# A change to a kernel

A Trainium2 kernel in Tile. Each change is traced through the code before it is run; then its result is given, and at the end why.

## The inputs

From the reference program:

~~~python
D_MODEL = 1024
BATCH = 1
SEQ = 1024
DEPTH = 2
HEAD_DIM = 64
N_HEADS = 4
GROUP_W = N_HEADS * HEAD_DIM
N_GROUPS = 4
D_MIX = N_GROUPS * GROUP_W
ROPE_THETA = 10000.0
ATT_BLOCK = 128
NEG = -1e30
LN_EPS = 1e-5
A_KV_HEADS = 2
A_WINDOW = 128
B_CONV = 4
B_CHUNK = 128
B_FBIAS_LO = 3.0
B_FBIAS_HI = 6.0
C_CHUNK = 64
C_EPS = 1e-6
CMP_LEN = 32
CMP_STRIDE = 16
SLC_LEN = 64
N_SEL = 8
NSA_WINDOW = 512
SLC_QBLOCK = 32
FORCE_SCORE = 1e6
DN_ALPHA = (2.0 * DEPTH) ** 0.25
DN_BETA = (8.0 * DEPTH) ** -0.25
SPLITS = (
    ('a_q', GROUP_W), ('a_k', A_KV_HEADS * HEAD_DIM), ('a_v', A_KV_HEADS * HEAD_DIM), ('a_z', GROUP_W),
    ('b_qk', 2 * GROUP_W), ('b_v', GROUP_W), ('b_if', 2 * N_HEADS), ('b_o', GROUP_W), ('b_z', GROUP_W),
    ('c_q', GROUP_W), ('c_f', GROUP_W), ('c_i', GROUP_W), ('c_z', GROUP_W),
    ('d_q', GROUP_W), ('d_kv', 6 * HEAD_DIM), ('d_g', 3 * N_HEADS), ('d_z', GROUP_W),
)
N_COLS = sum(size for _, size in SPLITS)
def setup_inputs(seed: int = 0) -> dict:
    key = jax.random.key(seed)
    ks = jax.random.split(key, 17)
    f32 = jnp.float32
    nrm = lambda k, shape, s: s * jax.random.normal(k, shape, f32)
    x = jax.random.normal(ks[0], (BATCH, SEQ, D_MODEL), f32)
    ln0_g = 1.0 + nrm(ks[1], (D_MODEL,), 0.02)
    ln0_b = nrm(ks[2], (D_MODEL,), 0.02)
    w_in = nrm(ks[3], (DEPTH, D_MODEL, N_COLS), D_MODEL ** -0.5)
    off_f = _col_offset('b_if') + N_HEADS
    b_in = nrm(ks[4], (DEPTH, N_COLS), 0.02)
    b_in = b_in.at[:, off_f:off_f + N_HEADS].add(jnp.linspace(B_FBIAS_LO, B_FBIAS_HI, N_HEADS, dtype=f32))
    a_sinks = nrm(ks[5], (DEPTH, N_HEADS), 0.5)
    b_conv_w = nrm(ks[6], (DEPTH, B_CONV, 2 * GROUP_W), B_CONV ** -0.5)
    b_conv_b = nrm(ks[7], (DEPTH, 2 * GROUP_W), 0.02)
    c_lb = nrm(ks[8], (DEPTH, GROUP_W), 0.5)
    c_norm_g = 1.0 + nrm(ks[9], (DEPTH, GROUP_W), 0.02)
    d_cmp_pe = nrm(ks[10], (DEPTH, 2, CMP_LEN, HEAD_DIM), 0.02)
    d_cmp_w1 = nrm(ks[11], (DEPTH, 2, CMP_LEN * HEAD_DIM, HEAD_DIM), (CMP_LEN * HEAD_DIM) ** -0.5)
    d_cmp_w2 = nrm(ks[12], (DEPTH, 2, HEAD_DIM, HEAD_DIM), HEAD_DIM ** -0.5)
    w_out = nrm(ks[13], (DEPTH, D_MIX, D_MODEL), DN_BETA * D_MIX ** -0.5)
    ln_g = 1.0 + nrm(ks[14], (DEPTH, D_MODEL), 0.02)
    ln_b = nrm(ks[15], (DEPTH, D_MODEL), 0.02)
    return {'x': x, 'ln0_g': ln0_g, 'ln0_b': ln0_b, 'w_in': w_in, 'b_in': b_in, 'a_sinks': a_sinks,
            'b_conv_w': b_conv_w, 'b_conv_b': b_conv_b, 'c_lb': c_lb, 'c_norm_g': c_norm_g,
            'd_cmp_pe': d_cmp_pe, 'd_cmp_w1': d_cmp_w1, 'd_cmp_w2': d_cmp_w2, 'w_out': w_out,
            'ln_g': ln_g, 'ln_b': ln_b}
def setup_inputs(seed=0):
    import zlib
    import numpy as np
    out = dict(_drawn_inputs(seed))
    spreads = {}
    factors = {'a_sinks': 8.0,
     'b_conv_b': 8.0,
     'c_lb': 6.222,
     'c_norm_g': 8.0,
     'd_cmp_pe': 8.0,
     'd_cmp_w1': 3.998}
    for name, (base, spread) in spreads.items():
        noise = np.random.default_rng([zlib.crc32(name.encode()), seed]).standard_normal(out[name].shape)
        drawn = base * np.exp(spread * noise) if base else spread * noise
        out[name] = jnp.asarray(drawn.astype(out[name].dtype))
    for name, factor in factors.items():
        out[name] = (out[name] * factor).astype(out[name].dtype)
    return out
~~~

## The kernel

This version passes the check below. Parts that the changes do not touch are left out, as marked.

~~~python
import math
from contextlib import ExitStack
import numpy as np
import concourse.bass as bass
import concourse.tile as tile
from concourse import mybir
from concourse._compat import with_exitstack
F32 = mybir.dt.float32
F32R = mybir.dt.float32r
BF16 = mybir.dt.bfloat16
I8 = mybir.dt.int8
AF = mybir.ActivationFunctionType
OP = mybir.AluOpType
AX = mybir.AxisListType
PSUM = bass.MemoryType.PSUM
T, D, DEPTH = 1024, 1024, 2
NT = T // 128
TH = T // 2
NTH = NT // 2
WB, AB, PB, PTB, PER_TILE = 6, 2, 6, 3, 1
SCALE_ORDER, SCALE_ACT = (1, 0, 3, 2), (1, 3)
HD, NH = 64, 4
NEG = -1e30
LN_EPS = 1e-5
C_EPS = 1e-6
ALPHA = (2.0 * DEPTH) ** 0.25
BIG = 2.0 ** 63
ROPE_THETA = 10000.0
N_CMP = 63
LEVELS = [1, 2, 4, 8, 16, 32, 64]
OFF = {}
# ... lines 32 to 37 left out
N_COLS = _o
def _r(name, a=0, n=None):
    return list(range(OFF[name] + a, OFF[name] + a + n))
def _perm(base):
    return [base + 64 * (2 * g + r) + d for r in range(2) for g in range(2) for d in range(64)]
_kv = OFF['d_kv']
CHUNKS = {
# ... lines 45 to 61 left out
CH_OFF = {}
_o = 0
for _n, _c in CHUNKS.items():
    CH_OFF[_n] = _o
    _o += len(_c)
assert _o == N_COLS
COL_ORDER = [c for v in CHUNKS.values() for c in v]
FEAT = ['dx', 'dz', 'cz', 'cf', 'cq', 'az', 'bz', 'bo', 'bq', 'bk']
FB = {}
# ... lines 71 to 74 left out
N_FB = _o
Y_ROWS = _perm(0) + list(range(256, 768)) + _perm(768)
# ... lines 77 to 80 left out
    lo = np.where(q[None, :] <= q[:, None], 0.0, NEG)
# ... lines 82 to 89 left out
    def tab(pos):
        ang = pos.astype(np.float32)[..., None] * inv
        cs, sn = np.cos(ang).astype(np.float32), np.sin(ang).astype(np.float32)
        return cs, sn
# ... lines 94 to 99 left out
    keep = np.where(forced | (j > cur), 0.0, 1.0)
    add = np.where(j > cur, NEG, np.where(forced, 1e6, 0.0))
# ... lines 102 to 123 left out
def bc(ap, n, axis):
    dims = [list(x) for x in ap.ap]
    dims.insert(1 + axis, [0, n])
    return bass.AP(tensor=ap.tensor, offset=ap.offset, ap=dims)
def raw(ap, off, dims):
    return bass.AP(tensor=ap.tensor, offset=ap.offset + off, ap=[list(ap.ap[0])] + [list(d) for d in dims])
@with_exitstack
def tile_hybrid(ctx, tc, I, out, dbg=None, depth=DEPTH):
    nc = tc.nc
    V, S, G, PE, SY = nc.vector, nc.scalar, nc.gpsimd, nc.tensor, nc.sync
    def f(ap):
        return ap.bitcast(F32)
    const = ctx.enter_context(tc.tile_pool(name="const", bufs=1))
    fix = ctx.enter_context(tc.tile_pool(name="fix", bufs=1))
    wp = ctx.enter_context(tc.tile_pool(name="wp", bufs=2))
    sm = ctx.enter_context(tc.tile_pool(name="sm", bufs=1))
    mp = ctx.enter_context(tc.tile_pool(name="mp", bufs=1))
    pj = ctx.enter_context(tc.tile_pool(name="pj", bufs=2, space=PSUM))
    psS = ctx.enter_context(tc.tile_pool(name="psS", bufs=3, space=PSUM))
    psT = ctx.enter_context(tc.tile_pool(name="psT", bufs=2, space=PSUM))
    dram = ctx.enter_context(tc.tile_pool(name="dram", bufs=2, space=bass.MemoryType.DRAM))
    psO = ctx.enter_context(tc.tile_pool(name="psO", bufs=1, space=PSUM))
    def cload(name, shape, q=SY):
        t_ = const.tile(shape, F32, name=name + "_sb")
        q.dma_start(t_, I[name])
        return t_
    def row_bc(src):
        return bass.AP(tensor=src.tensor, offset=src.offset, ap=[[0, 128], [1, src.shape[-1]]])
    acc = fix.tile([128, NTH, D], F32, tag="acc", name="acc")
    SY.dma_start(acc[:, 0, :], I['x'][0:128, :])
    ident = cload('ident', [128, 128])
    S.preload_act_table_set("natural_log_exp_and_others")
    def norm(x_t, gb, spread=False, dst=None):
        st = sm.tile([128, 2, 6], F32, tag="st", name="st", bufs=2)
        for j in range(2):
            V.bn_stats(out=st[:, j, :], in_=x_t[:, j * 512:(j + 1) * 512])
        mv = sm.tile([128, 2], F32, tag="mv", name="mv", bufs=2)
        V.bn_aggr(out=mv, in_=st)
        ve = sm.tile([128, 4], F32, tag="ve", name="ve", bufs=2)
        V.tensor_scalar(ve[:, 0:1], mv[:, 1:2], LN_EPS, None, op0=OP.add)
        S.activation(out=ve[:, 1:2], in_=ve[:, 0:1], func=AF.Ln)
        S.activation(out=ve[:, 2:3], in_=ve[:, 1:2], func=AF.Exp, scale=-0.5)
        V.tensor_tensor(ve[:, 1:2], ve[:, 2:3], ve[:, 2:3], op=OP.mult)
        V.tensor_tensor(ve[:, 1:2], ve[:, 1:2], ve[:, 0:1], op=OP.mult)
        V.tensor_scalar(ve[:, 1:2], ve[:, 1:2], -0.5, 1.5, op0=OP.mult, op1=OP.add)
        V.tensor_tensor(ve[:, 3:4], ve[:, 1:2], ve[:, 2:3], op=OP.mult)
        if spread:
            V.scalar_tensor_tensor(ve[:, 0:1], mv[:, 0:1], -1.0, ve[:, 3:4], op0=OP.mult, op1=OP.mult)
            S.activation(out=x_t, in_=x_t, func=AF.Identity, scale=ve[:, 3:4], bias=ve[:, 0:1])
            V.tensor_tensor(x_t, x_t, gb[0], op=OP.mult)
            G.tensor_tensor(x_t, x_t, gb[1], op=OP.add)
            return
        for j in range(2 if dst is not None else 1):
            c_ = slice(j * 512, (j + 1) * 512) if dst is not None else slice(0, D)
            V.scalar_tensor_tensor(x_t[:, c_], x_t[:, c_], mv[:, 0:1], gb[0][:, c_], op0=OP.subtract, op1=OP.mult)
            V.scalar_tensor_tensor(x_t[:, c_], x_t[:, c_], ve[:, 3:4], gb[1][:, c_], op0=OP.mult, op1=OP.add)
            if dst is not None:
                (SY if j else S).dma_start(dst[:, c_], x_t[:, c_])
    def load_gb(g, b, tag=None):
        if tag is not None:
            gb2 = mp.tile([128, 2, D], F32, tag=tag, name="gb2")
            gb = [gb2[:, 0, :], gb2[:, 1, :]]
        else:
            gb = [mp.tile([128, D], F32, tag="P", name="gb", bufs=PB) for _ in range(2)]
        SY.dma_start(gb[0], row_bc(g))
        SY.dma_start(gb[1], row_bc(b))
        return gb
    gb0 = load_gb(I['ln0_g'], I['ln0_b'])
    for t in range(1, NTH):
        S.dma_start(acc[:, t, :], I['x'][t * 128:(t + 1) * 128, :])
    cos = cload('cos', [128, NT, 32], S)
    sin = cload('sin', [128, NT, 32], S)
    masks = const.tile([128, 3, 128], F32R, name="masks_r")
    cmask = const.tile([128, NT, 64], F32R, name="cmask_r")
    identr = const.tile([128, 128], F32R, name="ident_r")
    rowok = const.tile([128, 1], F32, name="rowok_sb")
    rope_e = const.tile([32, 2, 64], F32, name="rope_e_sb")
    impk = const.tile([128, NTH, 2, 16], F32, name="impk_sb")
    lvm = const.tile([128, 7, 64], I8, name="lvm_i8")
    sel = const.tile([128, 1024], F32R, name="sel_sb")
    rowsel = const.tile([128, 8], F32, name="rowsel_sb")
    ones = const.tile([128, 128], F32, name="ones")
    G.memset(ones, 1.0)
    c_eps = const.tile([128, 1], F32, name="c_eps")
    G.memset(c_eps, C_EPS)
    G.tensor_copy(identr, ident)
    def load_consts():
        for name, dst in (('masks', masks), ('cmask', cmask), ('lvm', lvm), ('sel', sel)):
            d2 = dst.rearrange("p a b -> p (a b)") if len(dst.shape) == 3 else dst
            n = d2.shape[1]
            m_ = mp.tile([128, 1024], F32, tag="P", name="m_", bufs=PB)
            SY.dma_start(m_[:, :n], I[name] if len(I[name].shape) == 2 else I[name].rearrange("p a b -> p (a b)"))
            G.tensor_copy(d2, m_[:, :n])
        for name, dst in (('rowok', rowok), ('rope_e', rope_e), ('impk', impk), ('rowsel', rowsel)):
            SY.dma_start(dst, I[name])
    hT = {}
    def to_feature(h_t, t):
        for j in range(2):
            ps = pj.tile([128, 512], F32, tag="pj", name="ps_t")
            for i in range(4):
                PE.transpose(ps[:, i * 128:(i + 1) * 128], h_t[:, (4 * j + i) * 128:(4 * j + i + 1) * 128], ident)
            hi = hT['hi'][:, 4 * j:4 * j + 4, t * 128:(t + 1) * 128]
            lo = hT['lo'][:, 4 * j:4 * j + 4, t * 128:(t + 1) * 128]
            p3 = ps.rearrange("p (a b) -> p a b", a=4)
            S.copy(out=hi, in_=p3)
            V.tensor_tensor(lo, p3, f(hi), op=OP.subtract)
    def load_piece(src, n, nk=2, w=None):
        if w is None:
            w = wp.tile([128, 2, 552], F32R, tag="W", name="w_split", bufs=WB)
        wr = wp.tile([128, 552], F32, tag="wraw", name="w_raw", bufs=2)
        hi, lo, raw_ = w[:, 0, :nk * n], w[:, 1, :nk * n], wr[:, :nk * n]
        SY.dma_start(raw_, src)
        S.copy(out=hi, in_=raw_)
        G.tensor_tensor(lo, raw_, f(hi), op=OP.subtract)
        if nk == 1:
            return hi, lo
        return hi.rearrange("p (k n) -> p k n", k=nk), lo.rearrange("p (k n) -> p k n", k=nk)
    def load_in(l, ch):
        n = len(CHUNKS[ch])
        o = 8 * CH_OFF[ch]
        return [load_piece(I['w_in'][l, :, o + 2 * q_ * n:o + 2 * (q_ + 1) * n], n) for q_ in range(4)]
    def proj_tok(l, ch, evac, before=None):
        n = len(CHUNKS[ch])
        W = load_in(l, ch)
        bias = wp.tile([128, 276], F32, tag="bias", name="bias", bufs=1)
        SY.dma_start(bias[:, :n], row_bc(I['b_row'][l, CH_OFF[ch]:CH_OFF[ch] + n]))
        for t in range(NTH):
            if before is not None:
                before(t)
            ps = pj.tile([128, 512], F32, tag="pj", name="ps_p")
            for k in range(8):
                a = hT['hi'][:, k, t * 128:(t + 1) * 128]
                b = hT['lo'][:, k, t * 128:(t + 1) * 128]
                hi, lo = W[k // 2][0][:, k % 2, :], W[k // 2][1][:, k % 2, :]
                PE.matmul(ps[:, :n], a, hi, start=(k == 0), stop=False)
                PE.matmul(ps[:, :n], a, lo, start=False, stop=False)
                PE.matmul(ps[:, :n], b, hi, start=False, stop=(k == 7))
            evac(t, ps[:, :n], bias)
    def proj_feat(l, ch, evac):
        n = len(CHUNKS[ch])
        W = load_in(l, ch)
        for m in range(n // 128):
            ps = pj.tile([128, 512], F32, tag="pj", name="ps_f")
            for k in range(8):
                a = W[k // 2][0][:, k % 2, m * 128:(m + 1) * 128]
                b = W[k // 2][1][:, k % 2, m * 128:(m + 1) * 128]
                x1 = hT['hi'][:, k, :]
                x2 = hT['lo'][:, k, :]
                PE.matmul(ps, a, x1, start=(k == 0), stop=False)
                PE.matmul(ps, a, x2, start=False, stop=False)
                PE.matmul(ps, b, x1, start=False, stop=(k == 7))
            evac(m, ps)
    def sigmoid_to(e, src, nb):
        S.activation(out=e, in_=src, func=AF.Exp, scale=-1.0, bias=nb)
        V.tensor_scalar(e, e, BIG, None, op0=OP.min)
        S.activation(out=e, in_=e, func=AF.Ln, bias=1.0)
        S.activation(out=e, in_=e, func=AF.Exp, scale=-1.0)
    def rope(dst, src, H, ctab, stab, P=128, twice=False):
        t1 = sm.tile([128, 4, 64], F32, tag="rp1", name="rp1")[:P, :H]
        t2 = sm.tile([128, 4, 64], F32, tag="rp2", name="rp2")[:P, :H]
        G.tensor_tensor(t1.rearrange("p h (z d) -> p (h z) d", z=2), src.rearrange("p h (z d) -> p (h z) d", z=2),
                        bc(ctab, 2 * H, 0), op=OP.mult)
        sb = bc(stab, H, 0)
        G.tensor_tensor(t2[:, :, 0:32], src[:, :, 32:64], sb, op=OP.mult)
        G.tensor_tensor(t2[:, :, 32:64], src[:, :, 0:32], sb, op=OP.mult)
        if twice:
            t1, t2 = bc(t1, 2, 1), bc(t2, 2, 1)
        G.tensor_tensor(dst[..., 0:32], t1[..., 0:32], t2[..., 0:32], op=OP.subtract)
        G.tensor_tensor(dst[..., 32:64], t1[..., 32:64], t2[..., 32:64], op=OP.add)
    def stack_k(src, dst, P, w, extra=None):
        H = src.shape[1]
        ps = psT.tile([64, 4, 128], F32, tag="T", name="ps_k")
        for h in range(H):
            PE.transpose(ps[:, h, :P], src[:, h, :], ident[:P, :P])
        S.copy(out=dst[0:64], in_=ps[:, :H, :w])
        if extra is not None:
            S.copy(out=extra, in_=ps[:, 0, :w])
        V.tensor_tensor(dst[64:128], ps[:, :H, :w], f(dst[0:64]), op=OP.subtract)
    def stack_q(q_t):
        ps = psT.tile([128, 512], F32, tag="T", name="ps_q")
        for h in range(NH):
            PE.transpose(ps[:, h * 128:(h + 1) * 128], q_t[:, 128 * h:128 * h + 128], ident)
        A1 = mp.tile([128, 4, 128], F32R, tag="A1", name="A1", bufs=AB)
        A2 = mp.tile([128, 4, 128], F32R, tag="A2", name="A2", bufs=AB)
        a1 = A1.rearrange("p a b -> p (a b)")
        S.activation(out=a1, in_=ps, func=AF.Copy, scale=HD ** -0.5)
        V.scalar_tensor_tensor(A2.rearrange("p a b -> p (a b)"), ps, HD ** -0.5, f(a1), op0=OP.mult, op1=OP.subtract)
        return A1, A2
    def scores(i, k0, A1, A2, kcols, Kblk, weigh, win, sink=None, A3=None):
        nk = i + 1 - k0
# ... lines 314 to 316 left out
        stt = sm.tile([128, 4, 2, 4], F32, tag="stt", name="stt", bufs=3)
        P = []
        for c, (a, b) in enumerate(cuts):
# ... lines 320 to 322 left out
            Pc = [mp.tile([128, 2, 512], F32, tag="P", name="P", bufs=PB) for _ in range(2)]
            P.append(Pc)
            for h0 in range(0, NH, hb):
                Sp = psS.tile([128, 512], F32, tag="S", name="S_ps")[:, :hb * n].rearrange("p (h k) -> p h k", h=hb)
# ... lines 327 to 351 left out
        nm, sums, scl, tmp = (stt[:, z, 0:len(cuts), :] for z in range(4))
# ... lines 353 to 376 left out
    def values(sc, Vt, O, first, last):
        k0, cuts, P = sc
        nk = cuts[-1][1] // 128
        for c, (a, b) in enumerate(cuts):
            for kb in range(a // 128, b // 128):
                ps = psT.tile([128, 4, 128], F32, tag="T", name="ps_pt")
                for h in range(NH):
                    PE.transpose(ps[:, h, :], P[c][h // 2][:, h % 2, kb * 128 - a:kb * 128 - a + 128], ident)
                PT = mp.tile([128, 4, 128], F32, tag="PT", name="PT", bufs=PTB)
# ... lines 386 to 393 left out
    lay, hd = {}, {}
    def groups(stage):
        l, hf = stage // 2, stage % 2
        T0 = NTH * hf
        if hf == 0:
            fb = sm.tile([128, 2, N_FB], F32, tag="fb", name="fb", bufs=2)
# ... lines 400 to 403 left out
        gi = sm.tile([128, NTH, 20], F32, tag="gi", name="gi")
        def pb(ch, m):
            j = FB[ch] + m
            return fb[:, 0, j:j + 1], fb[:, 1, j:j + 1]
        def new_y():
            return mp.tile([128, 2, 2, TH], F32R, tag="Y", name="Y")
        def y_split(Y, t, yf):
            y3 = yf.rearrange("p (a b) -> p a b", a=2)
            hi = Y[:, 0, :, t * 128:(t + 1) * 128]
            S.copy(out=hi, in_=y3)
            G.tensor_tensor(Y[:, 1, :, t * 128:(t + 1) * 128], y3, f(hi), op=OP.subtract)
        last = stage == 2 * depth - 1
        def load_out(grp, keep=(None,) * 4):
            return [load_piece(I['w_out'][l, grp, j], 512, 1, keep[j]) for j in range(4)]
        def out_proj(grp, Y, first, W=None, tiles=range(NTH), more=None):
            W = W or load_out(grp)
            for t in tiles:
                for c2 in range(2):
                    ps = pj.tile([128, 512], F32, tag="pj", name="ps_o")
# ... lines 423 to 436 left out
            if dbg is not None and l == 0:
                yb = mp.tile([128, 2, TH], F32, tag="P", name="dbg_y", bufs=PB)
                V.tensor_tensor(yb, f(Y[:, 0]), f(Y[:, 1]), op=OP.add)
                SY.dma_start(dbg[hf, :, 2 * grp:2 * grp + 2, :], yb)
        def proj_silu(ch, Z, scale=None):
            def ev(m, ps):
                b, nb = pb(ch, m)
                z = Z[:, m, :]
                sigmoid_to(z, ps, nb)
                if scale is not None:
                    V.tensor_scalar(z, z, scale(m), None, op0=OP.mult)
                V.scalar_tensor_tensor(z, ps, b, z, op0=OP.add, op1=OP.mult)
            proj_feat(l, ch, ev)
        def new_z(nm):
            return mp.tile([128, 2, TH], F32, tag="Z", name=nm, bufs=2)
        def ev_q(dst):
            def ev(t, ps, bias):
                qt = sm.tile([128, 4, 64], F32, tag="qt", name="qt")
                V.tensor_tensor(qt, ps.rearrange("p (h d) -> p h d", h=4), bias[:, :256].rearrange("p (h d) -> p h d", h=4),
                                op=OP.add)
                rope(dst[:, t, :].rearrange("p (h z d) -> p h z d", h=4, z=2), qt, 4, cos[:, T0 + t, :], sin[:, T0 + t, :],
                     twice=True)
            return ev
        def ev_kv(dst, Vt, extra=None, rest=None, T1=T0):
            def ev(t, ps, bias):
                kt = sm.tile([128, 2, 64], F32, tag="qt", name="kt")
                V.tensor_tensor(kt.rearrange("p a b -> p (a b)"), ps[:, 0:128], bias[:, 0:128], op=OP.add)
                V.tensor_tensor(Vt[:, T1 + t].rearrange("p a b -> p (a b)"), ps[:, 128:256], bias[:, 128:256], op=OP.add)
                if rest is not None:
                    V.tensor_tensor(rest[:, t, :], ps[:, 256:276], bias[:, 256:276], op=OP.add)
                kr = sm.tile([128, 2, 64], F32, tag="kr", name="kr")
                rope(kr, kt, 2, cos[:, T0 + t, :], sin[:, T0 + t, :])
                c_ = slice((T1 + t) * 128, (T1 + t + 1) * 128)
                stack_k(kr, dst[:, 0:2, c_], 128, 128, extra=None if extra is None else extra[0:64, c_])
            return ev
        def group_D():
            hT['hi'] = fix.tile([128, 8, TH], F32R, tag="hThi", name="hT_hi")
            hT['lo'] = fix.tile([128, 8, TH], F32R, tag="hTlo", name="hT_lo")
            def bring(t):
                if stage == 0:
                    h_t = acc[:, t, :]
                    norm(h_t, gb0)
                else:
                    h_t = mp.tile([128, D], F32, tag="P", name="h_t", bufs=PB)
                    SY.dma_start(h_t, hd[hf][t])
                to_feature(h_t, t)
            if hf == 0:
                lay['Vd'] = mp.tile([128, NT, 2, 64], F32, tag="Vd", name="Vd")
                lay['KD'] = mp.tile([128, 3, T], F32R, tag="KD", name="KD")
                for j in range(2):
                    oh = mp.tile([16, 512], F32, tag="P", name="oh", bufs=PB)
                    SY.dma_start(oh, I['onehot'][:, 512 * j:512 * j + 512])
                    G.tensor_copy(lay['KD'][64:80, 2, 512 * j:512 * j + 512], oh)
                lay['vc'] = sm.tile([64, 64], F32, tag="vc", name="vc")
                G.memset(lay['vc'], 0.0)
                lay['Kc'] = sm.tile([128, 1, 64], F32R, tag="Kc", name="Kc")
                lay['xtail'] = sm.tile([128, 16], F32, tag="xtail", name="xtail")
            Vd, KD, vc, Kc, xtail = (lay[k] for k in ('Vd', 'KD', 'vc', 'Kc', 'xtail'))
            qd = mp.tile([128, NTH, 512], F32, tag="q", name="qd")
            proj_tok(l, 'dq', ev_q(qd), bring)
            if stage == 0:
                load_consts()
            yield
            XT = mp.tile([128, 2, 544], F32, tag="ca", name="XT")
            SY.dma_start(XT[:, :, 528:544], I['pe'][l])
            kv_rows = (slice(0, 64), slice(64, 128))
            if hf == 1:
                for z, rows in enumerate(kv_rows):
                    G.tensor_copy(XT[rows, z, 0:16], xtail[rows])
            def ev_dx(m, ps):
                b, nb = pb('dx', 0)
                for z, rows in enumerate(kv_rows):
                    S.activation(out=XT[rows, z, 16:528], in_=ps[rows], func=AF.Identity, bias=b[rows])
                    if hf == 0:
                        G.tensor_copy(xtail[rows], XT[rows, z, 512:528])
                V.tensor_copy(XT[64:128, 0, 0:528], XT[0:64, 0, 16:544])
                S.copy(out=XT[0:64, 1, 0:528], in_=XT[64:128, 1, 16:544])
            proj_feat(l, 'dx', ev_dx)
            yield
            w1 = [mp.tile([128, 16, 64], F32, tag="P", name="w1", bufs=PB) for _ in range(2)]
            for z in range(2):
                SY.dma_start(w1[z], I['w1'][l, :, z])
            w2 = sm.tile([128, 64], F32, tag="w2", name="w2")
            SY.dma_start(w2, I['w2'][l])
            nb_, x0, pc = (31, 16, 32) if hf == 0 else (32, 0, 33)
            Hps = psO.tile([128, 256], F32, tag="O", name="Hps")
# ... lines 523 to 526 left out
            hb = sm.tile([128, 1], F32, tag="hb", name="hb")
            V.tensor_copy(hb, Hps[:, pc:pc + 1])
            hx = sm.tile([128, 32], F32, tag="hx", name="hx")
            V.tensor_scalar(hx, Hps[:, 0:32], hb[:, 0:1], None, op0=OP.add)
            hs = sm.tile([128, 32], F32, tag="hs", name="hs")
            sigmoid_to(hs, hx, 0.0)
            V.tensor_tensor(hx, hx, hs, op=OP.mult)
            c_ps = [psS.tile([32, 64], F32, tag="S", name="c_ps") for _ in range(2)]
# ... lines 535 to 537 left out
            kc = sm.tile([32, 2, 64], F32, tag="Ad", name="kc")
            G.memset(kc, 0.0)
            V.tensor_copy(kc[0:nb_, 0, :], c_ps[0][0:nb_, :])
            rope(kc[:, 1:2, :], kc[:, 0:1, :], 1, rope_e[:, hf, 0:32], rope_e[:, hf, 32:64], P=32)
            stack_k(kc[:, 1:2, :], Kc[:, :, 32 * hf:32 * hf + 32], 32, 32)
            proj_tok(l, 'dkv', ev_kv(KD, Vd, KD[:, 2, :], gi))
            gs = sm.tile([128, NTH, NH, 3], F32, tag="gs", name="gs")
            gsv = gs.rearrange("p t a b -> p t (a b)")
            S.activation(out=gsv, in_=gi[:, :, 0:12], func=AF.Exp, scale=-1.0)
            V.tensor_scalar(gsv, gsv, 1.0, None, op0=OP.add)
            V.reciprocal(gsv, gsv)
            yield
            Y = new_y()
            nc_ = 32 * (hf + 1)
            yield 'mix'
            def front(t):
# ... lines 554 to 556 left out
                if hf == 1:
                    A3 = mp.tile([80, 4, 128], F32R, tag="A3", name="A3", bufs=AB)
                    G.tensor_copy(A3[0:64], f(A2[0:64]))
                Sc = psS.tile([128, 512], F32, tag="S", name="Sc")
# ... lines 561 to 565 left out
                cs = sm.tile([128, 4, 4], F32, tag="cs", name="cs")
                V.tensor_reduce(out=cs[:, 0, :], in_=Sc3, axis=AX.X, op=OP.max)
                Pc = sm.tile([128, 4, 64], F32, tag="Ad", name="Pc")
# ... lines 569 to 577 left out
                if hf == 1:
                    pn = sm.tile([128, 65], F32, tag="pn", name="pn")
# ... lines 580 to 583 left out
                    im = sm.tile([128, 4, 16], F32, tag="im", name="im")
# ... lines 585 to 597 left out
            def middle(t, fr):
                A1, A2, A3, Pc, im, win = fr
                if hf == 1:
                    mt = psT.tile([128, 128], F32, tag="T", name="mt")
# ... lines 602 to 605 left out
                pcT = psT.tile([64, 4, 128], F32, tag="T", name="pcT")
                for h in range(NH):
                    PE.transpose(pcT[0:nc_, h, :], Pc[:, h, :nc_], ident)
                PcT = mp.tile([128, 4, 128], F32, tag="PT", name="PcT", bufs=PTB)
                S.copy(out=PcT[0:nc_], in_=pcT[0:nc_])
                O = psO.tile([128, 256], F32, tag="O", name="O")
# ... lines 612 to 621 left out
            for t in range(NTH):
# ... lines 623 to 629 left out
                yf = sm.tile([128, 256], F32, tag="yf", name="yf", bufs=2)
# ... lines 631 to 635 left out
        def group_C():
            Vc = mp.tile([128, NTH, 256], F32, tag="Vrec", name="Vc")
            proj_tok(l, 'ci', lambda t, ps, bias: V.tensor_tensor(Vc[:, t, :], ps, bias[:, :256], op=OP.add))
            yield
            if hf == 0:
                cg = sm.tile([128, 2], F32, tag="cg", name="cg")
                SY.dma_start(cg, I['cng'][l])
                lb = sm.tile([128, 2, 8], F32, tag="lb", name="lb")
# ... lines 644 to 658 left out
                lay['St'] = sm.tile([128, 2, 64], F32, tag="St", name="St")
            cg, lb, St = lay['cg'], lay['lb'], lay['St']
            KQ = mp.tile([128, 2, NTH, 2, 128], F32, tag="KQ", name="KQ")
            ca = mp.tile([128, NTH, 2, 128], F32, tag="ca", name="ca")
            def ev_cf(m, ps):
                b, nb = pb('cf', m)
                s = ca[:, :, m, :]
                sigmoid_to(s, ps.rearrange("p (c t) -> p c t", c=4), nb)
                V.tensor_scalar(s, s, lb[:, m, 7:8], lb[:, m, 6:7], op0=OP.mult, op1=OP.add)
                V.tensor_scalar(KQ[:, 0, :, m, :], s, -1.0, 1.0, op0=OP.mult, op1=OP.add)
                V.tensor_scalar(s, s, 1.0 / BIG, None, op0=OP.max)
                S.activation(out=s, in_=s, func=AF.Ln)
# ... lines 671 to 675 left out
            def ev_cq(m, ps):
                b, nb = pb('cq', m)
                s, p3 = KQ[:, 1, :, m, :], ps.rearrange("p (c t) -> p c t", c=4)
                sigmoid_to(s, p3, nb)
                V.scalar_tensor_tensor(s, p3, b, s, op0=OP.add, op1=OP.mult)
# ... lines 681 to 685 left out
            Y = new_y()
            yield 'mix'
            def front(c):
                a2 = ca[:, c].rearrange("p m t -> p (m t)")
                E = [mp.tile([128, 4, 256], F32, tag="P", name="E", bufs=PB) for _ in range(2)]
# ... lines 691 to 702 left out
                qe = sm.tile([128, 256], F32, tag="qe", name="qe", bufs=2)
                S.activation(out=qe, in_=a2, func=AF.Exp)
                dec = sm.tile([128, 2], F32, tag="dec", name="dec", bufs=3)
# ... lines 706 to 715 left out
                Ad = sm.tile([128, 2, 2, 64], F32, tag="Ad", name="Ad")
                for part in range(2):
                    SAB = [psS.tile([128, 4, 2, 64], F32, tag="S", name="S_ab") for _ in range(2)]
# ... lines 719 to 742 left out
                Af = mp.tile([128, 2, 2, 128], F32, tag="A1", name="Af", bufs=AB)
# ... lines 744 to 751 left out
            for c in range(NTH):
# ... lines 753 to 756 left out
                if i < NT - 1:
                    kt_ps = psT.tile([128, 256], F32, tag="T", name="kt_ps")
                    for ct in range(2):
                        PE.transpose(kt_ps[:, ct * 128:(ct + 1) * 128], E[1][:, 3, ct * 128:(ct + 1) * 128], ident)
                    kh = sm.tile([128, 4, 64], F32, tag="kh", name="kh")
                    S.copy(out=kh.rearrange("p a b -> p (a b)"), in_=kt_ps)
                O = psO.tile([128, 256], F32, tag="O", name="Oc")
# ... lines 764 to 774 left out
                if i < NT - 1:
                    s_ps = psT.tile([128, 2, 64], F32, tag="T", name="s_ps")
# ... lines 777 to 787 left out
                sq = sm.tile([128, 256], F32, tag="sq", name="sq")
                S.activation(out=sq, in_=O, func=AF.Square)
                ms = psT.tile([128, 256], F32, tag="T", name="ms")
# ... lines 791 to 796 left out
                yf = sm.tile([128, 256], F32, tag="yf", name="yfc", bufs=2)
# ... lines 798 to 802 left out
        def group_A():
            if hf == 0:
                lay['Va'] = mp.tile([128, NTH + 1, 2, 64], F32, tag="Va", name="Va")
                lay['KA'] = mp.tile([128, 2, TH + 128], F32R, tag="KA", name="KA")
                lay['sk'] = sm.tile([128, 2, NH], F32, tag="sk", name="sk")
# ... lines 808 to 815 left out
            qa = mp.tile([128, NTH, 512], F32, tag="q", name="qa")
# ... lines 817 to 821 left out
            Y = new_y()
            yield 'mix'
            def front(t):
                i = T0 + t
                A1, A2 = stack_q(qa[:, t, :])
                k0 = max(0, i - 1)
                return scores(i, k0, A1, A2,
                              lambda h, a, b: KA[:, h // 2, 128 * (k0 - T0 + 1) + a:128 * (k0 - T0 + 1) + b], None,
                              None, 128, sink=sk)
            fr = front(0)
            yield 'front'
            for t in range(NTH):
# ... lines 834 to 836 left out
                O = psO.tile([128, 256], F32, tag="O", name="Oa")
                values(sc, lambda kb, g: Va[:, kb - T0 + 1, g, :], O, True, True)
                yf = sm.tile([128, 256], F32, tag="yf", name="yfa", bufs=2)
# ... lines 840 to 849 left out
        def group_B():
            Vb = mp.tile([128, NTH, NH, 65], F32, tag="Vrec", name="Vb")
            G.memset(Vb[:, :, :, 64:65], 1.0)
            def ev_bv(t, ps, bias):
                V.tensor_tensor(Vb[:, t, :, 0:64], ps.rearrange("p (h d) -> p h d", h=4),
                                bias[:, :256].rearrange("p (h d) -> p h d", h=4), op=OP.add)
            proj_tok(l, 'bv', ev_bv)
            yield
            QK = mp.tile([128, 4, TH], F32, tag="KQ", name="QK")
            if hf == 0:
                lay['cw'] = sm.tile([128, 4, 5], F32, tag="cw", name="cw")
                SY.dma_start(lay['cw'], I['convw'][l])
                lay['ct'] = sm.tile([128, 4, 3], F32, tag="ctail", name="ctail")
                G.memset(lay['ct'], 0.0)
                lay['Cs'] = sm.tile([128, 2, 2, 65], F32, tag="Cs", name="Cs")
                G.memset(lay['Cs'], 0.0)
                lay['m'] = sm.tile([128, 1], F32, tag="mcar", name="mcar")
            cw, ctail, Cs, mcar = lay['cw'], lay['ct'], lay['Cs'], lay['m']
            def ev_conv(base):
                def ev(m, ps):
                    j = base + m
                    b, nb = pb('bq' if base == 0 else 'bk', m)
                    if m == 0:
                        lay['xc'] = mp.tile([128, 2, 3 + TH], F32, tag="ca", name="xc")
                    xc = lay['xc'][:, m, :]
                    G.tensor_copy(xc[:, 0:3], ctail[:, j, :])
                    S.activation(out=xc[:, 3:], in_=ps, func=AF.Identity, bias=b)
                    if hf == 0:
                        G.tensor_copy(ctail[:, j, :], xc[:, TH:TH + 3])
                    a_ = QK[:, j, :]
                    V.tensor_scalar(a_, xc[:, 3:], cw[:, j, 3:4], cw[:, j, 4:5], op0=OP.mult, op1=OP.add)
                    for tap in range(3):
                        V.scalar_tensor_tensor(a_, xc[:, tap:tap + TH], cw[:, j, tap:tap + 1], a_, op0=OP.mult, op1=OP.add)
                    s = xc[:, 3:]
                    sigmoid_to(s, a_, 0.0)
                    V.scalar_tensor_tensor(a_, a_, (HD ** -0.5 if base == 0 else 1.0), s, op0=OP.mult, op1=OP.mult)
                return ev
            def gate_z():
                Zb = new_z("Zb")
                proj_silu('bz', Zb)
                return Zb
            def gate_o(Zb):
                sb = mp.tile([128, 2, TH], F32, tag="ca", name="sb")
                def ev_bo(m, ps):
                    b, nb = pb('bo', m)
                    s = sb[:, m, :]
                    sigmoid_to(s, ps, nb)
                    G.tensor_tensor(Zb[:, m, :], Zb[:, m, :], s, op=OP.mult)
                proj_feat(l, 'bo', ev_bo)
# ... lines 899 to 902 left out
            lf = mp.tile([128, 4, 128], F32, tag="PT", name="lf", bufs=PTB)
# ... lines 904 to 913 left out
            r_ps = psT.tile([128, 2, 128], F32, tag="T", name="r_ps")
            for z in range(2):
                PE.transpose(r_ps[:, z, :], lf[:, z, :], ident)
            R = mp.tile([128, 4, 128], F32, tag="A2", name="R", bufs=AB)
            rB, rU, rM, rE = (R[:, z, :] for z in range(4))
            rk = sm.tile([128, 4], F32, tag="rk", name="rk")
            rk2 = sm.tile([128, 2, 128], F32, tag="hb4", name="rk2")
            RH = sm.tile([128, 128], F32R, tag="RH", name="RH")
# ... lines 922 to 935 left out
            RB = mp.tile([128, 6, 128], F32R, tag="RB", name="RB")
# ... lines 937 to 943 left out
            u_ps = psT.tile([128, 2, 128], F32, tag="T", name="u_ps")
            PE.transpose(u_ps[:, 0, :], rU, ident)
            PE.transpose(u_ps[:, 1, :], rB, ident)
            uc = sm.tile([128, 2, 4, 4], F32, tag="uc", name="uc")
# ... lines 948 to 955 left out
            Y = new_y() if not last else None
            yield 'mix'
            def front(c):
                i = T0 + c
                cs_ = slice(c * 128, (c + 1) * 128)
                SW = [psS.tile([128, 512], F32, tag="S", name="SW") for _ in range(2)]
# ... lines 962 to 971 left out
                W = mp.tile([128, 4, 128], F32, tag="A1", name="Wb", bufs=AB)
# ... lines 973 to 975 left out
                wl = sm.tile([128, 2, 4], F32, tag="wl", name="wl", bufs=3)
                G.tensor_copy(wl[:, 0, :], W[:, :, 127])
                PTb = mp.tile([128, 4, 128], F32, tag="PT", name="PTb", bufs=PTB)
# ... lines 979 to 982 left out
                xb = psT.tile([128, 2, 128], F32, tag="T", name="xb")
                PE.matmul(xb, sel[:, 512 + c * 128:512 + (c + 1) * 128], RB[:, 4:6, :], start=True, stop=True)
                WE = sm.tile([128, 2, 128], F32, tag="sq", name="WE")
                S.activation(out=WE, in_=xb, func=AF.Exp)
                G.tensor_copy(wl[:, 1, 0:2], WE[:, :, 127])
                if i > 0:
                    qw = sm.tile([128, 2, 128], F32, tag="qe", name="qw", bufs=2)
                    G.tensor_tensor(qw, QK[:, 0:2, cs_], WE, op=OP.mult)
                return PTb, qw, wl
            if l < depth - 1:
                hd[hf] = dram.tile([NTH, 128, D], F32, tag=f"hs{hf}", name=f"hs{hf}")
            def finish(t, gb):
                dst = out[(T0 + t) * 128:(T0 + t + 1) * 128, :] if l == depth - 1 else hd[hf][t]
                if T0 + t == NT - 1 and l == depth - 1:
                    norm(acc[:, t, :], gb, dst=dst)
                else:
                    norm(acc[:, t, :], gb, spread=True)
                    SY.dma_start(dst, acc[:, t, :])
            def mixed(c, fr, hb):
                i = T0 + c
                PTb, qw, wl = fr
                ND = psO.tile([128, NH, 65], F32, tag="O", name="ND")
# ... lines 1005 to 1009 left out
                dn = sm.tile([128, 2, NH], F32, tag="dn", name="dn", bufs=2)
# ... lines 1011 to 1015 left out
            def gated(c, hb, Zb):
                h_ps = psT.tile([128, 2, 128], F32, tag="T", name="h_ps")
                for p in range(2):
                    PE.transpose(h_ps[:, p, :], hb[:, 2 * p:2 * p + 2, :].rearrange("p a b -> p (a b)"), ident)
                if Zb is None:
                    Zb = gate_z()
                    gate_o(Zb)
                yf = sm.tile([128, 256], F32, tag="yf", name="yfb", bufs=2)
                V.tensor_tensor(yf.rearrange("p (a b) -> p a b", a=2), h_ps, Zb[:, :, c * 128:(c + 1) * 128], op=OP.mult)
                return Zb, yf
            def state(c, wl):
# ... lines 1027 to 1029 left out
                kt_ps = psT.tile([128, 256], F32, tag="T", name="ktb_ps")
                for p in range(2):
                    PE.transpose(kt_ps[:, p * 128:(p + 1) * 128], QK[:, 2 + p, c * 128:(c + 1) * 128], ident)
                kw = sm.tile([128, 4, 64], F32, tag="kh", name="kw")
                V.tensor_tensor(kw, kt_ps.rearrange("p (h d) -> p h d", h=4),
                                wl[:, 0, :].unsqueeze(2).to_broadcast([128, 4, 64]), op=OP.mult)
                s_ps = psT.tile([128, 2, 65], F32, tag="T", name="sb_ps")
# ... lines 1037 to 1048 left out
            if last:
                hbs = mp.tile([128, NTH, NH, 64], F32, tag="P", name="hbs", bufs=PB)
# ... lines 1051 to 1057 left out
            if last:
                gb = load_gb(I['ln_g'][l], I['ln_b'][l])
                k3 = mp.tile([128, 3, 2, 512], F32R, tag="KD", name="wo_k")
                k1 = mp.tile([128, 2, 512], F32R, tag="Vd", name="wo_v")
                WA, WB_ = load_out(0), load_out(1, [k3[:, 0], k3[:, 1], k3[:, 2], k1])
                for c in range(NTH):
                    YB = mp.tile([128, 2, 2, 128], F32R, tag="P", name="YB", bufs=PB)
# ... lines 1065 to 1071 left out
            for c in range(NTH):
# ... lines 1073 to 1075 left out
                hb = sm.tile([128, NH, 64], F32, tag="hb4", name="hb4")
# ... lines 1077 to 1087 left out
    def norm_ahead(t):
        if t == 0:
            lay['gb'] = load_gb(I['ln0_g'], I['ln0_b'])
            hd[1] = dram.tile([NTH, 128, D], F32, tag="hs1", name="hd1")
        h_t = mp.tile([128, D], F32, tag="P", name="h_a", bufs=PB)
        SY.dma_start(h_t, I['x'][(NTH + t) * 128:(NTH + t + 1) * 128, :])
        norm(h_t, lay['gb'], spread=True)
        SY.dma_start(hd[1][t], h_t)
    def projections(g_, n):
        for _ in range(n):
            if next(g_) == 'mix':
                return True
        return False
# ... lines 1101 to 1115 left out
def prep(inputs):
    g = {k: np.asarray(v) for k, v in inputs.items()}
    L = g['w_in'].shape[0]
# ... lines 1119 to 1132 left out
    def pairs(v):
        lo, hi = v[:, :, :16], v[:, :, 16:]
        kv = [np.concatenate([lo[:, 0], hi[:, 0]], 2), np.concatenate([hi[:, 1], lo[:, 1]], 2)]
        return np.ascontiguousarray(np.stack(kv, 1).swapaxes(2, 3).swapaxes(1, 2))
# ... lines 1137 to 1141 left out
def build(arrays, depth=DEPTH, debug=False):
    import concourse.bacc as _bacc
    nc = _bacc.Bacc("TRN2", target_bir_lowering=False, num_devices=1, dynamic_dma_scratch_size=1024)
    I = {k: nc.dram_tensor(f"in_{k}", v.shape, mybir.dt.from_np(v.dtype), kind="ExternalInput").ap()
         for k, v in arrays.items()}
    out = nc.dram_tensor("out_0", [T, D], F32, kind="ExternalOutput").ap()
    dbg = nc.dram_tensor("dbg", [2, 128, 8, TH], F32, kind="ExternalOutput").ap() if debug else None
    with tile.TileContext(nc, schedule_with_timeline_sim=True) as tc:
        tile_hybrid(tc, I, out, dbg=dbg, depth=depth)
    return nc
def kernel(**inputs):
    from concourse.bass_utils import run_bass_kernel_spmd as _run
    arrays = prep(inputs)
    nc = build(arrays)
    r = _run(nc, [{f"in_{k}": v for k, v in arrays.items()}], core_ids=[0])
    return np.asarray(r.results[0]["out_0"]).reshape(1, T, D)
~~~

## The check

Each version is built for the chip and then run in the instruction-level simulator with its race detector on. The run must end, and the outputs must be finite and agree with the reference within bounds. A version can fail by a data race, a semaphore race, a deadlock, NaN or inf, wrong values, a read of memory that it has not written, or a refusal by the build. The simulator fills memory that was never written with NaN and refuses most reads of bytes that still belong to an earlier tile. Tile gives a tile its slot at its first write; tiles of one tag take their slots in the order in which the code first writes them, while other ready work may be reordered; a deadlock over slots is found when the kernel is built.

## Change 1, to the kernel above

~~~diff
--- before.py
+++ after.py
@@ -152,15 +152,23 @@
     acc = fix.tile([128, NTH, D], F32, tag="acc", name="acc")
     SY.dma_start(acc[:, 0, :], I['x'][0:128, :])
     ident = cload('ident', [128, 128])
+    first_raw, splits = [], {}
     S.preload_act_table_set("natural_log_exp_and_others")
-    def norm(x_t, gb, spread=False, dst=None):
-        st = sm.tile([128, 2, 6], F32, tag="st", name="st", bufs=2)
-        for j in range(2):
-            V.bn_stats(out=st[:, j, :], in_=x_t[:, j * 512:(j + 1) * 512])
+    def norm(x_t, gb, spread=False, dst=None, halves=False, sums=False):
         mv = sm.tile([128, 2], F32, tag="mv", name="mv", bufs=2)
-        V.bn_aggr(out=mv, in_=st)
         ve = sm.tile([128, 4], F32, tag="ve", name="ve", bufs=2)
-        V.tensor_scalar(ve[:, 0:1], mv[:, 1:2], LN_EPS, None, op0=OP.add)
+        if sums:
+            junk = mp.tile([128, D], F32, tag="P", name="junk", bufs=PB)
+            S.activation(out=junk, in_=x_t, func=AF.Identity, accum_out=mv[:, 1:2])
+            V.tensor_scalar(mv[:, 0:1], mv[:, 1:2], 1.0 / D, None, op0=OP.mult)
+            S.activation(out=junk, in_=x_t, func=AF.Square, scale=-1.0, bias=mv[:, 0:1], accum_out=ve[:, 1:2])
+            V.tensor_scalar(ve[:, 0:1], ve[:, 1:2], 1.0 / D, LN_EPS, op0=OP.mult, op1=OP.add)
+        else:
+            st = sm.tile([128, 2, 6], F32, tag="st", name="st", bufs=2)
+            for j in range(2):
+                V.bn_stats(out=st[:, j, :], in_=x_t[:, j * 512:(j + 1) * 512])
+            V.bn_aggr(out=mv, in_=st)
+            V.tensor_scalar(ve[:, 0:1], mv[:, 1:2], LN_EPS, None, op0=OP.add)
         S.activation(out=ve[:, 1:2], in_=ve[:, 0:1], func=AF.Ln)
         S.activation(out=ve[:, 2:3], in_=ve[:, 1:2], func=AF.Exp, scale=-0.5)
         V.tensor_tensor(ve[:, 1:2], ve[:, 2:3], ve[:, 2:3], op=OP.mult)
@@ -173,22 +181,29 @@
             V.tensor_tensor(x_t, x_t, gb[0], op=OP.mult)
             G.tensor_tensor(x_t, x_t, gb[1], op=OP.add)
             return
-        for j in range(2 if dst is not None else 1):
-            c_ = slice(j * 512, (j + 1) * 512) if dst is not None else slice(0, D)
+        halves = halves or dst is not None
+        for j in range(2 if halves else 1):
+            c_ = slice(j * 512, (j + 1) * 512) if halves else slice(0, D)
             V.scalar_tensor_tensor(x_t[:, c_], x_t[:, c_], mv[:, 0:1], gb[0][:, c_], op0=OP.subtract, op1=OP.mult)
             V.scalar_tensor_tensor(x_t[:, c_], x_t[:, c_], ve[:, 3:4], gb[1][:, c_], op0=OP.mult, op1=OP.add)
             if dst is not None:
                 (SY if j else S).dma_start(dst[:, c_], x_t[:, c_])
-    def load_gb(g, b, tag=None):
+    def load_gb(g, b, tag=None, q=SY):
         if tag is not None:
             gb2 = mp.tile([128, 2, D], F32, tag=tag, name="gb2")
             gb = [gb2[:, 0, :], gb2[:, 1, :]]
         else:
             gb = [mp.tile([128, D], F32, tag="P", name="gb", bufs=PB) for _ in range(2)]
-        SY.dma_start(gb[0], row_bc(g))
-        SY.dma_start(gb[1], row_bc(b))
+        q.dma_start(gb[0], row_bc(g))
+        q.dma_start(gb[1], row_bc(b))
         return gb
-    gb0 = load_gb(I['ln0_g'], I['ln0_b'])
+    gb0 = load_gb(I['ln0_g'], I['ln0_b'], q=S)
+    for j in range(2):
+        w_ = mp.tile([128, 2, 512], F32, tag="P", name="w_raw0", bufs=PB)
+        for z in range(2):
+            o_ = 8 * CH_OFF['dq'] + (2 * j + z) * 512
+            SY.dma_start(w_[:, z, :], I['w_in'][0, :, o_:o_ + 512])
+            first_raw.append(w_[:, z, :])
     for t in range(1, NTH):
         S.dma_start(acc[:, t, :], I['x'][t * 128:(t + 1) * 128, :])
     cos = cload('cos', [128, NT, 32], S)
@@ -214,6 +229,7 @@
             m_ = mp.tile([128, 1024], F32, tag="P", name="m_", bufs=PB)
             SY.dma_start(m_[:, :n], I[name] if len(I[name].shape) == 2 else I[name].rearrange("p a b -> p (a b)"))
             G.tensor_copy(d2, m_[:, :n])
+    def load_tables():
         for name, dst in (('rowok', rowok), ('rope_e', rope_e), ('impk', impk), ('rowsel', rowsel)):
             SY.dma_start(dst, I[name])
     hT = {}
@@ -227,21 +243,28 @@
             p3 = ps.rearrange("p (a b) -> p a b", a=4)
             S.copy(out=hi, in_=p3)
             V.tensor_tensor(lo, p3, f(hi), op=OP.subtract)
-    def load_piece(src, n, nk=2, w=None):
+    def load_piece(src, n, nk=2, w=None, raw_=None):
         if w is None:
             w = wp.tile([128, 2, 552], F32R, tag="W", name="w_split", bufs=WB)
-        wr = wp.tile([128, 552], F32, tag="wraw", name="w_raw", bufs=2)
-        hi, lo, raw_ = w[:, 0, :nk * n], w[:, 1, :nk * n], wr[:, :nk * n]
-        SY.dma_start(raw_, src)
+        hi, lo = w[:, 0, :nk * n], w[:, 1, :nk * n]
+        if raw_ is None:
+            raw_ = wp.tile([128, 552], F32, tag="wraw", name="w_raw", bufs=2)[:, :nk * n]
+            SY.dma_start(raw_, src)
         S.copy(out=hi, in_=raw_)
-        G.tensor_tensor(lo, raw_, f(hi), op=OP.subtract)
+        splits['last'] = G.tensor_tensor(lo, raw_, f(hi), op=OP.subtract)
         if nk == 1:
             return hi, lo
         return hi.rearrange("p (k n) -> p k n", k=nk), lo.rearrange("p (k n) -> p k n", k=nk)
     def load_in(l, ch):
         n = len(CHUNKS[ch])
         o = 8 * CH_OFF[ch]
-        return [load_piece(I['w_in'][l, :, o + 2 * q_ * n:o + 2 * (q_ + 1) * n], n) for q_ in range(4)]
+        W = []
+        for q_ in range(4):
+            W.append(load_piece(I['w_in'][l, :, o + 2 * q_ * n:o + 2 * (q_ + 1) * n], n,
+                                raw_=first_raw.pop(0) if first_raw else None))
+            if q_ == 0:
+                splits[ch] = splits['last']
+        return W
     def proj_tok(l, ch, evac, before=None):
         n = len(CHUNKS[ch])
         W = load_in(l, ch)
@@ -449,8 +472,11 @@
             proj_feat(l, ch, ev)
         def new_z(nm):
             return mp.tile([128, 2, TH], F32, tag="Z", name=nm, bufs=2)
-        def ev_q(dst):
+        def ev_q(dst, keep=None):
             def ev(t, ps, bias):
+                if keep is not None:
+                    V.tensor_tensor(keep[:, t, :], ps, bias[:, :256], op=OP.add)
+                    return
                 qt = sm.tile([128, 4, 64], F32, tag="qt", name="qt")
                 V.tensor_tensor(qt, ps.rearrange("p (h d) -> p h d", h=4), bias[:, :256].rearrange("p (h d) -> p h d", h=4),
                                 op=OP.add)
@@ -475,7 +501,7 @@
             def bring(t):
                 if stage == 0:
                     h_t = acc[:, t, :]
-                    norm(h_t, gb0)
+                    norm(h_t, gb0, halves=(t == 0), sums=(t > 0))
                 else:
                     h_t = mp.tile([128, D], F32, tag="P", name="h_t", bufs=PB)
                     SY.dma_start(h_t, hd[hf][t])
@@ -483,19 +509,21 @@
             if hf == 0:
                 lay['Vd'] = mp.tile([128, NT, 2, 64], F32, tag="Vd", name="Vd")
                 lay['KD'] = mp.tile([128, 3, T], F32R, tag="KD", name="KD")
+                lay['vc'] = sm.tile([64, 64], F32, tag="vc", name="vc")
+                G.memset(lay['vc'], 0.0)
+                lay['Kc'] = sm.tile([128, 1, 64], F32R, tag="Kc", name="Kc")
+                lay['xtail'] = sm.tile([128, 16], F32, tag="xtail", name="xtail")
+            def block_rows():
                 for j in range(2):
                     oh = mp.tile([16, 512], F32, tag="P", name="oh", bufs=PB)
                     SY.dma_start(oh, I['onehot'][:, 512 * j:512 * j + 512])
                     G.tensor_copy(lay['KD'][64:80, 2, 512 * j:512 * j + 512], oh)
-                lay['vc'] = sm.tile([64, 64], F32, tag="vc", name="vc")
-                G.memset(lay['vc'], 0.0)
-                lay['Kc'] = sm.tile([128, 1, 64], F32R, tag="Kc", name="Kc")
-                lay['xtail'] = sm.tile([128, 16], F32, tag="xtail", name="xtail")
             Vd, KD, vc, Kc, xtail = (lay[k] for k in ('Vd', 'KD', 'vc', 'Kc', 'xtail'))
             qd = mp.tile([128, NTH, 512], F32, tag="q", name="qd")
-            proj_tok(l, 'dq', ev_q(qd), bring)
+            qk = mp.tile([128, NTH, 256], F32, tag="P", name="q_keep", bufs=PB) if stage == 0 else None
+            proj_tok(l, 'dq', ev_q(qd, qk), bring)
             if stage == 0:
-                load_consts()
+                load_tables()
             yield
             XT = mp.tile([128, 2, 544], F32, tag="ca", name="XT")
             SY.dma_start(XT[:, :, 528:544], I['pe'][l])
@@ -541,6 +569,16 @@
             rope(kc[:, 1:2, :], kc[:, 0:1, :], 1, rope_e[:, hf, 0:32], rope_e[:, hf, 32:64], P=32)
             stack_k(kc[:, 1:2, :], Kc[:, :, 32 * hf:32 * hf + 32], 32, 32)
             proj_tok(l, 'dkv', ev_kv(KD, Vd, KD[:, 2, :], gi))
+            if stage == 0:
+                with tc.issue_after(splits['dkv'].ins):
+                    for t in range(NTH):
+                        rope(qd[:, t, :].rearrange("p (h z d) -> p h z d", h=4, z=2), qk[:, t, :].rearrange("p (h d) -> p h d", h=4),
+                             4, cos[:, T0 + t, :], sin[:, T0 + t, :], twice=True)
+                        if t == 0:
+                            load_consts()
+            if hf == 0:
+                with tc.issue_after(splits['dkv'].ins):
+                    block_rows()
             gs = sm.tile([128, NTH, NH, 3], F32, tag="gs", name="gs")
             gsv = gs.rearrange("p t a b -> p t (a b)")
             S.activation(out=gsv, in_=gi[:, :, 0:12], func=AF.Exp, scale=-1.0)
~~~

### Trace

1. The diff in order.
 - `norm` gains `halves` and `sums`. `sums` takes a `junk` tile of tag "P" and uses two ScalarE activations with `accum_out` into `mv[:, 1:2]` and `ve[:, 1:2]`.
 - `load_gb` gains `q`; gb0 goes on S.
 - Two `w_raw0` tiles (tag "P", 4096 B each) are filled by four SY DMAs and put in `first_raw`.
 - `load_consts` is split, and the second half becomes `load_tables`.
 - `load_piece` takes `raw_` and records its GpSimd subtract in `splits`; `load_in` records piece 0 of each chunk.
 - `ev_q` gains `keep`.
 - `bring` picks halves for t=0 and sums for t>0.
 - The onehot copies move into `block_rows`.
 - `q_keep` (tag "P", 4·256·4 = 4096 B) holds the dq projection at stage 0. Its ropes, `load_consts` and `block_rows` run after the dkv projection under `tc.issue_after`.

2. Arithmetic of `sums`. The first activation is Identity with accumulator into `mv[:, 1:2]`, the sum over 1024. V then writes `mv[:, 0:1]` = sum/1024. The second computes Square(-1·x + mean) = (mean − x)², accumulated into `ve[:, 1:2]`. V writes `ve[:, 0:1]` = that/1024 + 1e-5, the same quantity as bn variance plus LN_EPS. Afterwards `ve[:, 1:2]` is overwritten by Ln, whose input is `ve[:, 0:1]`. The centring reads `mv[:, 0:1]`, the mean. The two-pass form has no cancellation. All of it is fp32.

3. Does the accumulator start from old bytes of `mv`? The Trainium skill's page on ScalarE activation tables says the output is the sum of fp32 results along the free dim in the engine's accumulator. It names no read of the destination, so unwritten `mv` bytes are not an input. The scale is an immediate, and the bias is a `[128,1]` SBUF pointer at fp32, both legal. Square and Identity are both used elsewhere beside Exp and Ln (`sq` in `group_C`, `ev_dx`), so no new function is brought in.

4. Ordering inside `sums`. S writes mv[:,1], V reads it and writes mv[:,0], S reads that as bias, V reads ve[:,1]. Each crossing goes through tracked tiles, so a wait is emitted. `junk` is written twice and read by nobody, both times on S; the second write also follows V's answer to the first.

5. Tag "P" slots, six of them. First writes in code order: gb, gb, w_raw0, w_raw0 (four slots). `q_keep` is first written in `evac(0)`, since the tile() call takes nothing: five. bring(1) comes after evac(0), so junk1 is the sixth. junk2 in bring(2) needs a seventh. By then pieces 0 to 3 of dq have been split in `load_in`, which precedes bring(0) in code, so both w_raw0 slots can free, and junk1 can free once its two activations end. Neither depends on junk2. junk3 is the same. gb stays until bring(3), and q_keep stays longer. The peak that must be held at once is 2 + 1 + 1 = 4. No cycle.

6. Later "P" users before q_keep frees: w1, w1, four `m_`, and two `oh`. With q_keep held, w1 and w1 make three, and three m_ make six. The fourth m_ needs either w1 freed (its readers are the Hps matmuls, earlier in code) or an m_ freed. The m_ copies are on GpSimd after rope t=0, which needs `qk`, cos, sin, rp1, rp2 and the slot of `qd`, beside its `issue_after` edge. `load_consts` sits inside the loop at t=0, so ropes 1 to 3 come later in code, and the m_ slots do not depend on q_keep freeing: five other slots rotate. That closes.

7. Does `issue_after` add a backward edge? `splits['dkv']` is the piece 0 subtract of the dkv load, traced before any instruction of the block, on GpSimd. The ropes, the four copies and the oh copies are GpSimd instructions pointing to an earlier one on the same queue. That subtract needs a W slot and a wraw slot, freed by dx matmuls and splits already earlier in code. Nothing there waits for `qd`, `masks` or `KD` rows 64:80. The m_ DMAs are on SY and carry no edge.

8. First weights. `n` for dq: the ropes and `bias[:, :256]` make it 256, so the pieces start at o + 512·q_. The preload uses `8*CH_OFF['dq'] + (2*j+z)*512`, giving 0, 512, 1024, 1536. The pops go in the same order. `raw_` is [128,512] and `hi` is `w[:, 0, :512]`: the shapes match. Could another chunk pop them? Every projection reads hT, which `group_D` creates, and its first projection is dq. The driver is left out, but no projection can precede that one. After four pops `first_raw` is empty, and later loads take the DMA branch. The two z DMAs write disjoint halves of one tile, and the split reads each after its write.

9. Kept queries. For t=0..3, V writes `keep[:, t, :]` = ps + bias, 256 wide. The rope reads it as 4×64, the same contents as the old `qt`, with cos and sin at T0+t = t. All 512 columns of `qd[:, t]` are written: h 4, z 2, d 64, `twice` giving both copies. GpSimd reads only SBUF. `qd` is read in `front` through stack_q in the mix phase, after the third yield. The `t` in this loop belongs to group_D's scope and no closure uses it before it is rebound; `front(t)` takes its own.

10. Moved constants. `rope_e` is read at the kc rope, and `load_tables` still runs before the first yield. `rowok` and `impk` come with it. masks, cmask, lvm and sel are now written before the third yield. Is there a reader earlier? The printed lines between dq and dkv (XT, w1, Hps, sigmoid_to, kc rope, stack_k) name none; stack_k uses `ident`. The few left-out lines around Hps and c_ps hold matmuls on w1 and w2 as far as the tiles show, and are not guessed at further. The visible reader of sel is in group_B's front.

11. KD rows. `block_rows` writes KD[64:80, 2, :], all 1024 columns. `ev_kv` writes KD[0:64, 2, c_] through `extra`, and `dst[:, 0:2]`, so they are disjoint. A3 with 80 rows exists only for hf==1, one stage later. At stage 2 `splits['dkv']` has been rebound by that stage's load, and KD's single slot is taken by its first write in ev_kv after stage 1's last read.

12. Halves at t=0: columns 0:512 and 512:1024, each with both V operations, `dst` None, so no DMA. The path with `dst` keeps `halves` true. mv, ve and st have two buffers each, read and freed within one norm.

13. Space: every added tile fits the 4096-byte "P" slot, and no tag was added. PSUM is untouched.

14. Weighing. The riskiest new access is the late read of `q_keep` while "P" rotates; it closes because the m_ and oh tiles need only five slots and rope t=0 depends on nothing behind them. The next is a constant read before `load_consts`; the printed readers lie after the third yield, with a small remainder in left-out lines. No fault was found, so the forecast is a pass.

Verdict before the run: it passes the check (chance of passing: 85 in 100).

### Result

The version passed the check. It also gave the right result on a Trainium2 chip.

## Why change 1 passed

A near version read memory that it had not written, or went out of bounds:

~~~text
RuntimeError: Attempt to read data for sbuf tensor rope_e_sb_110 (id: 18) accessed memory that's uninitialized
~~~

From that version to this one:

~~~diff
--- before.py
+++ after.py
@@ -230,4 +230,5 @@
             SY.dma_start(m_[:, :n], I[name] if len(I[name].shape) == 2 else I[name].rearrange("p a b -> p (a b)"))
             G.tensor_copy(d2, m_[:, :n])
+    def load_tables():
         for name, dst in (('rowok', rowok), ('rope_e', rope_e), ('impk', impk), ('rowsel', rowsel)):
             SY.dma_start(dst, I[name])
@@ -522,4 +523,6 @@
             qk = mp.tile([128, NTH, 256], F32, tag="P", name="q_keep", bufs=PB) if stage == 0 else None
             proj_tok(l, 'dq', ev_q(qd, qk), bring)
+            if stage == 0:
+                load_tables()
             yield
             XT = mp.tile([128, 2, 544], F32, tag="ca", name="XT")
~~~

The place where this change could most easily have broken is the deferral of constants. `load_consts` now runs inside `if t == 0:` after `proj_tok(l, 'dkv', ...)`, yet `rope_e` is read before that projection, by `rope(kc[:, 1:2, :], kc[:, 0:1, :], 1, rope_e[:, hf, 0:32], rope_e[:, hf, 32:64], P=32)`. The passing version splits the loader. `load_tables()` is called right after the dq projection, before the first `yield`, and issues `SY.dma_start(dst, I[name])` for `rowok`, `rope_e`, `impk` and `rowsel`. The kc rope comes later in the same generator, so Tile sees a write before the read and orders the two.

The near version lacks `def load_tables():` and its call, so the `rope_e` DMA stayed in the late `load_consts`. Its message names `rope_e_sb_110` as uninitialized; the kc rope is likely the reading instruction, as no other printed line reads `rope_e`. The rule comes from the message and the code: a dependency on a constant exists only if its write stands before the read in program order.

The simulator run and the separate chip run both gave the right result.

The trace in hindsight. The forecast was right. Step 10 decided it: "`rope_e` is read at the kc rope, and `load_tables` still runs before the first yield."

Step 7 is false in "freed by dx matmuls". With `WB` = 6, dq takes four W tiles and dx four, so the dkv piece 0 is the ninth; dx holds at most four slots, and the one it takes is freed by dq matmuls. No cycle follows either way.

Steps 9 and 10 rested on left-out lines for the first readers of `qd`, `masks`, `cmask`, `lvm` and `sel`, and step 8 on the left-out driver. The pass settles those doubts, and the accumulator doubt of step 3, for this version.

To carry over. When a grouped constant load is moved later, find the first read of each constant in the group separately, and check that its write still stands before that read in program order.
